# A change to a kernel

A Trainium2 kernel in raw Bass. Each change is traced through the code before it is run; then its result is given, and at the end why.

## The inputs

From the reference program:

~~~python
D_MODEL = 1024
BATCH = 1
SEQ = 256
DEPTH = 2
DEC_BATCH = 8
DEC_SEQ = 1
PAST_LEN = 1024
PAGE_SIZE = 128
N_MIXERS = 4
GROUP_WIDTH = D_MODEL // N_MIXERS
HEAD_DIM = 64
N_GROUP_HEADS = GROUP_WIDTH // HEAD_DIM
MIX_WIDTH = N_MIXERS * GROUP_WIDTH
D_FF = ((8 * D_MODEL // 3 + 127) // 128) * 128
ROPE_THETA = 500000.0
ROPE_DIM = HEAD_DIM // 4
DILATED_PATTERNS = ((128, 1), (512, 4), (2048, 16))
WINDOW_MAX = 2048
FOX_BLOCK = 128
FORGET_BIAS_MEAN = 3.0
GDN_CHUNK = 64
CONV_W = 4
GMLP_CHUNK = 128
NORM_EPS = 1e-6
PROJ_SIZES = (GROUP_WIDTH,) * 3 + (GROUP_WIDTH,) * 3 + (N_GROUP_HEADS,) + (GROUP_WIDTH,) * 4 + (N_GROUP_HEADS,) * 2 + (GROUP_WIDTH,) * 2
PROJ_WIDTH = sum(PROJ_SIZES)
kernel_name = 'hybrid_dilated_fox_gdn_gmlp_decoder_step'
~~~

The reference program's inputs, by name, type and shape:

~~~text
x_prompt: float32 [1, 256, 1024]
x_sample: float32 [8, 1, 1024]
cache_fox_k: float32 [80, 2, 128, 4, 64]
cache_fox_v: float32 [80, 2, 128, 4, 64]
cache_fox_logf: float32 [80, 2, 128, 4]
page_table: int32 [8, 8]
state_swa_k: float32 [8, 2, 1024, 4, 64]
state_swa_v: float32 [8, 2, 1024, 4, 64]
state_gdn_s: float32 [8, 2, 4, 64, 64]
state_gdn_conv: float32 [8, 2, 3, 768]
norm_g: float32 [2, 6, 1024]
w_in: float32 [2, 1024, 3084]
w_out: float32 [2, 1024, 1024]
out_norm_g: float32 [2, 4, 4, 64]
fox_bias: float32 [2, 4]
gdn_conv_w: float32 [2, 4, 768]
gdn_a_log: float32 [2, 4]
gdn_dt_bias: float32 [2, 4]
gmlp_ws: float32 [2, 4, 128, 128]
gmlp_bs: float32 [2, 4, 128]
gmlp_norm_g: float32 [2, 256]
ffn1_gate: float32 [2, 1024, 2816]
ffn1_up: float32 [2, 1024, 2816]
ffn1_down: float32 [2, 2816, 1024]
ffn2_gate: float32 [2, 1024, 2816]
ffn2_up: float32 [2, 1024, 2816]
ffn2_down: float32 [2, 2816, 1024]
~~~

## The kernel

This version passes the check below. Parts that the changes do not touch are left out, as marked.

~~~python
from contextlib import ExitStack
import numpy as np
import concourse.bass as bass
from concourse import mybir
F32 = mybir.dt.float32
F32R = mybir.dt.float32r
I32 = mybir.dt.int32
ALU = mybir.AluOpType
ACT = mybir.ActivationFunctionType
AX = mybir.AxisListType
RMAX = bass.bass_isa.ReduceOp.max
P = 128
D = 1024
KT = D // P
# ... lines 15 to 17 left out
N = L + B
DEPTH = 2
FF = 2816
FT = FF // P
# ... lines 22 to 41 left out
def constants():
# ... lines 43 to 55 left out
    put("mean", np.full((P, P), 1 / D))
# ... lines 57 to 99 left out
PER = {
# ... lines 101 to 105 left out
    "mm_done1": 77, "n_hi": 24, "n_ready": 24, "o_att": 2, "o_hi": 8, "o_mm": 2, "o_turned": 8, "oc_in": 16,
# ... lines 107 to 111 left out
    "slot_ones": 2, "slot_zero": 4, "so": 1, "so_mm": 2, "sq": 48, "ss": 6, "ss_acc": 6, "st": 1, "state_in": 288, "stored": 288,
    "tm_act": 2, "tok_act": 14, "tok_dve": 7, "tt0": 1, "tt_turned": 2, "turned": 21, "up_taken": 44, "v_in0": 704, "v_in1": 704,
    "v_n": 1, "v_new": 1, "v_own": 1, "vn": 2, "vn_mm": 2, "w_hi0": 94, "w_hi1": 94, "w_lo0": 94, "w_lo1": 94, "w_raw0": 752, "w_raw1": 752,
    "x_new": 24, "y_copied": 24, "y_mm0": 6, "y_mm1": 6, "ys0": 6, "ys1": 6, "z_mm0": 6, "z_mm1": 6,
}
def build(nc, io):
    GU_P, DN_P, WI_P, WO_P = FT // 2, KT, 7, 2
    PH = ["gu1", "dn1", "wi", "wo", "gu2", "dn2"]
    PAIRS = dict(zip(PH, [GU_P, DN_P, WI_P, WO_P, GU_P, DN_P]))
    P0 = {n: sum(PAIRS[m] for m in PH[:k]) for k, n in enumerate(PH)}
    INC = {"gu1": 2, "dn1": 1, "wi": 2, "wo": 2, "gu2": 2, "dn2": 1}
    TOTAL = {n: PAIRS[n] * INC[n] - (1 if n == "wi" else 0) for n in PH}
    M0 = {n: sum(TOTAL[m] for m in PH[:k]) for k, n in enumerate(PH)}
    FULL = ((0, 1024), (1024, 2048))
    HALVES = {"gu1": FULL, "dn1": ((0, 768), (768, 1408)), "wi": FULL, "wi_last": ((0, 256), (256, 512)),
              "wo": FULL, "gu2": FULL, "dn2": ((0, 768), (768, 1408))}
    ctx = ExitStack()
    with ctx:
# ... lines 130 to 136 left out
        x = place("x", [P, KT, N])
        const = place("const", [P, NCONST])
        ptab = place("ptab", [1, B * NPG], I32)
        ss_acc = place("ss_acc", [P, N])
# ... lines 141 to 160 left out
        raw = [place(f"raw{s}", [P, 2048]) for s in range(2)]
        whi = [place(f"whi{s}", [P, 2048], F32R) for s in range(2)]
        wlo = [place(f"wlo{s}", [P, 2048], F32R) for s in range(2)]
# ... lines 164 to 185 left out
        yt = place("yt", [P, KT, N], at=k_at)
        sq8 = place("sq8", [P, KT, N], at=k_at + 4 * KT * N)
        v_at = here[0]
        vslot = place("vslot", [P, 2, NKT, GW + 1])
        nhi = place("nhi", [P, KT, N], F32R, at=v_at)
        nlo = place("nlo", [P, KT, N], F32R, at=v_at + 4 * KT * N)
# ... lines 192 to 229 left out
        ps = ctx.enter_context(nc.psum_tensor("ps", [P, 8, 512], F32))
        def C(name, rows_=P):
            a, n = COL[name]
            return const[0:rows_, a:a + n]
# ... lines 234 to 245 left out
        def S(name):
            if name not in sems:
                sems[name] = ctx.enter_context(nc.semaphore(name))
            return sems[name]
        lay = [0]
        def V(name, n, ahead=0):
            return n + PER[name] * (lay[0] + ahead)
        def gain(of, e, t):
            return gains[:, of % 2, 8 * e + t:8 * e + t + 1]
        class Chain:
            def __init__(self, eng, name):
                self.eng, self.name, self.n = eng, name, 0
            def __call__(self, ins):
                ins.then_inc(S(self.name), 1)
                self.n += 1
# ... lines 261 to 266 stand in the diff
                sp.dma_start(const[:, 0:P], io["const"][:, 0:P]).then_inc(S("id_in"), 16)
                for a in range(NT):
                    sp.dma_start(xin[:, a, :], io["x_prompt"][0, a * P:(a + 1) * P, :]).then_inc(S("x_in"), 16)
                sp.dma_start(xin[0:B, 2, :], io["x_sample"].rearrange("b t d -> (b t) d")).then_inc(S("x_in"), 16)
                def load_gains(of):
                    sp.dma_start(gin[0:48, :], io["norm_g"][of].rearrange("i (t p) -> (i t) p", p=P)).then_inc(S("gain_in"), 16)
                load_gains(0)
                for l in range(DEPTH):
                    lay[0] = l
                    def load(name, s, pair, dst, src):
                        if not (isinstance(pair, int) and pair == 0 and l == 0):
                            sp.wait_ge(S(f"w_lo{s}"), V(f"w_lo{s}", 2 * pair))
                        sp.dma_start(dst, src).then_inc(S(f"w_raw{s}"), 16)
                    def wide(s, pair, w, j):
                        load("", s, pair, kt_view(raw[s][:, :], 8),
                             w.rearrange("(k p) m -> p k m", p=P)[:, :, bass.ds(j * 256, 256)])
                    def gu(k, j):
                        base = P0[f"gu{k}"]
                        wide(0, base + j, io[f"ffn{k}_gate"][l], j)
                        wide(1, base + j, io[f"ffn{k}_up"][l], j)
                    def dn(k, j):
                        base = P0[f"dn{k}"]
                        v = io[f"ffn{k}_down"][l].rearrange("(k p) m -> p k m", p=P)
                        for s in range(2):
                            load("", s, base + j, kt_view(raw[s][:, 0:1408], 11), v[:, 11 * s:11 * s + 11, bass.ds(j * P, P)])
# ... lines 292 to 329 left out
                    with sp.Fori(0, DN_P) as j:
                        dn(1, j)
                        pages(j * 3 + 4 * (GU_P - 1), 3)
                    with sp.Fori(0, WI_P - 1) as j:
                        for s in range(2):
                            load("", s, P0["wi"] + j, kt_view(raw[s][:, :], 8),
                                 io["w_in"][l].rearrange("(k p) m -> p k m", p=P)[:, :, bass.ds(j * 512 + s * 256, 256)])
                    for s in range(2):
                        load("", s, P0["wi"] + WI_P - 1, kt_view(raw[s][:, 0:512], 4),
# ... lines 339 to 386 left out
                    for s in range(2):
                        sp.wait_ge(S(f"mm_done{s}"), V(f"mm_done{s}", M0["wo"]))
# ... lines 389 to 444 left out
                    def wo(j, s):
                        load("", s, P0["wo"] + j, kt_view(raw[s][:, :], 8),
                             io["w_out"][l].rearrange("(k p) m -> p k m", p=P)[:, :, j * 512 + s * 256:j * 512 + s * 256 + 256])
                    sp.wait_ge(S("s_red"), V("s_red", 16))
                    wo(0, 0)
# ... lines 450 to 462 left out
                    wo(0, 1)
                    for s in range(2):
                        wo(1, s)
                    if l + 1 < DEPTH:
# ... lines 467 to 469 left out
                    with sp.Fori(0, DN_P) as j:
                        dn(2, j)
# ... lines 472 to 477 left out
                sp.wait_ge(S("stored"), 288 * DEPTH)
            @blk.scalar
            def _(act):
                ch = Chain(act, "act_ch")
                for l in range(DEPTH):
                    lay[0] = l
                    last = lambda n: {"wi": "wi_last"}.get(n, n)
                    def hi(n, j, s, special=None, ahead=0):
                        pair = P0[n] + j
                        act.wait_ge(S(f"w_raw{s}"), V(f"w_raw{s}", 16 * (pair + 1), ahead))
                        done = M0[n] + INC[n] * j
                        if not (isinstance(done, int) and done == 0 and l + ahead == 0):
# ... lines 490 to 495 stand in the diff
                            hi(*nxt, 0)
                        for f in range(2):
                            act.wait_ge(S("gate_taken"), V("gate_taken", 22 * (k - 1) + 2 * j + f + 3))
                            act.activation(s_t[:, f, :], s_t[:, f, :], ACT.Silu).then_inc(S("silu"), 1)
                        if not first:
                            hi(*nxt, 0)
                        for f in range(2):
                            act.wait_ge(S("h_full"), V("h_full", 22 * (k - 1) + 2 * j + f + 1))
# ... lines 504 to 522 stand in the diff
                        ch(act.activation(r, ps[:, 7, 0:N], ACT.Ln, bias=C("eps")))
                        act.activation(r, r, ACT.Exp, scale=-0.5).then_inc(S("rms"), 1)
                    def load_table():
                        act.preload_act_table_set("natural_log_exp_and_others")
                    def pre(e, ahead=0):
                        for t in range(KT):
                            act.wait_ge(S("x_new"), V("x_new", 8 * (e // 2) + t + 1, ahead))
                            act.activation(nhi[:, t, :], x[:, t, :], ACT.Copy, scale=gain(l + ahead, e, t)).then_inc(S("n_hi"), 1)
                            act.activation(sq8[:, t, :], x[:, t, :], ACT.Square).then_inc(S("sq"), 1)
                    if l == 0:
                        act.sem_inc(S("gate_taken"), 2)
# ... lines 534 to 540 stand in the diff
                    act.wait_ge(S("row_in"), V("row_in", 7 * 16))
                    act.activation(mul12[:, 4:8], a_log[:, :], ACT.Exp).then_inc(S("a_exp"), 1)
                    with act.Fori(1, GU_P - 1) as j:
                        gu_step(1, j, ("gu1", j + 1))
                    gu_step(1, GU_P - 1, ("dn1", 0))
                    with act.Fori(0, DN_P // 2 - 1) as q:
# ... lines 547 to 553 stand in the diff
                        hi("wi", j + 1, 0, special=nxt)
                        hi("wi", j + 1, 1, special=nxt)
                    with act.Fori(0, WI_P - 2) as j:
                        wi_step(j, None)
                    wi_step(WI_P - 2, "wi_last")
                    for g in range(7):
                        w = 512 if g < 6 else 12
                        c0 = 0 if g < 6 else P - 12
                        bk = 3 * (g % 2)
                        act.wait_ge(S("turned"), V("turned", 3 * g + 1))
                        act.activation(tok[:, 0, 512 * g:512 * g + w], ps[:, bk, c0:c0 + w], ACT.Copy).then_inc(S("tok_act"), 1)
                        act.wait_ge(S("turned"), V("turned", 3 * g + 3))
                        act.activation(smp[:, 512 * g:512 * g + w], ps[0:B, bk + 2, c0:c0 + w], ACT.Copy).then_inc(S("tok_act"), 1)
# ... lines 567 to 583 left out
                    def probs_out(m):
                        for i, k in enumerate((0, 2)):
                            act.wait_ge(S("p_turned"), V("p_turned", 3 * m + k + 1))
                            act.activation(ptr[:, k, :], ps[:, k, :], ACT.Copy).then_inc(S("ptr_act"), 1)
# ... lines 588 to 601 left out
                    act.activation(ck[:, 0, 0:512], ps[:, 4, :], ACT.Copy).then_inc(S("ck_act"), 1)
                    act.activation(ck[:, 0, 512:896], ps[:, 5, 0:384], ACT.Copy).then_inc(S("ck_act"), 1)
# ... lines 604 to 613 left out
                    act.activation(qkT[:, :, 0:P], ps[:, 4, :].rearrange("p (t n) -> p t n", t=4), ACT.Copy).then_inc(S("qk_act"), 1)
# ... lines 615 to 624 left out
                    act.activation(kqT[:, 0:2, :, 0:P], ps[:, 4, :].rearrange("p (k a n) -> p k a n", k=2, a=2), ACT.Copy).then_inc(S("kq_act"), 1)
                    act.activation(kqT[:, 2, :, 0:P], ps[:, 5, 0:256].rearrange("p (a n) -> p a n", a=2), ACT.Copy).then_inc(S("kq_act"), 1)
                    sample_exp(1)
                    act.wait_ge(S("tt_turned"), V("tt_turned", 2))
                    for t in range(NT):
                        act.activation(tm[:, t, :], ps[:, 4 + t, :], ACT.Copy).then_inc(S("tm_act"), 1)
# ... lines 631 to 657 left out
                    hi("wo", 0, 0)
# ... lines 659 to 662 left out
                    ch(act.activation(small[0:B, 96:104], small[0:B, 96:104], ACT.Ln, bias=C("eps", B), scale=1.0 / HD))
                    act.activation(small[0:B, 96:104], small[0:B, 96:104], ACT.Exp, scale=-0.5).then_inc(S("mix_r"), 1)
                    hi("wo", 0, 1)
                    for t in range(KT):
                        act.wait_ge(S("o_turned"), V("o_turned", t + 1))
                        act.activation(nhi[:, t, :], ps[:, t, 0:N], ACT.Copy).then_inc(S("o_hi"), 1)
                    for j in range(WO_P):
                        nxt = ("wo", 1) if j == 0 else ("gu2", 0)
# ... lines 671 to 679 stand in the diff
                    with act.Fori(1, GU_P - 1) as j:
                        gu_step(2, j, ("gu2", j + 1))
                    gu_step(2, GU_P - 1, ("dn2", 0))
                    with act.Fori(0, DN_P // 2 - 1) as q:
                        dn_pair(2, q, [("dn2", 2 * q + 1), ("dn2", 2 * q + 2)])
# ... lines 685 to 691 stand in the diff
                for t in range(KT):
                    act.wait_ge(S("y_turned"), t + 1)
                    act.activation(xin[:, 0:2, t * P:(t + 1) * P], ps[:, t % 4, 0:L].rearrange("p (a n) -> p a n", a=2), ACT.Copy).then_inc(S("y_taken"), 1)
                    act.activation(xin[0:B, 2, t * P:(t + 1) * P], ps[0:B, t % 4, L:L + P], ACT.Copy).then_inc(S("y_taken"), 1)
            @blk.gpsimd
            def _(pool):
                ch = Chain(pool, "pool_ch")
                pool.memset(gate_in[:, :, :], 0.0).then_inc(S("init"), 1)
                pool.memset(param12[:, :], 0.0).then_inc(S("init"), 1)
                pool.memset(oms[:, :, :], 0.0).then_inc(S("init"), 1)
                pool.memset(cum[:, :], 0.0).then_inc(S("init"), 1)
                for l in range(DEPTH):
                    lay[0] = l
                    tt_ = pool.tensor_tensor
# ... lines 706 to 715 stand in the diff
                    if l:
                        for s in range(2):
                            pool.wait_ge(S(f"mm_done{s}"), V(f"mm_done{s}", 0))
                    pool.memset(cwin[:, :], 0.0).then_inc(S("cw_zero"), 1)
                    for e in range(3):
                        sumsq(e)
                    pool.wait_ge(S("ss_acc"), V("ss_acc", 3))
                    pool.wait_ge(S("x_new"), V("x_new", 16))
                    pool.wait_ge(S("sq"), V("sq", 24))
# ... lines 725 to 727 left out
                    for s in range(2):
                        pool.wait_ge(S(f"mm_done{s}"), V(f"mm_done{s}", M0["wo"]))
# ... lines 730 to 782 left out
                        sumsq(e)
            @blk.vector
            def _(dve):
                ch = Chain(dve, "dve_ch")
                for l in range(DEPTH):
                    lay[0] = l
                    tt2, ts, stt, red = dve.tensor_tensor, dve.tensor_scalar, dve.scalar_tensor_tensor, dve.tensor_reduce
                    def lo(n, j, s, special=None, ahead=0):
# ... lines 791 to 796 stand in the diff
                            dve.wait_ge(S("mm_done0"), V("mm_done0", M0[n] + 2 * j + f + 1))
                            tt2(s_t[:, f, :], ps[:, f, 0:N], r_pre, ALU.mult).then_inc(S("gate_taken"), 1)
                        lo(*nxt, 0)
                        for f in range(2):
                            dve.wait_ge(S("mm_done1"), V("mm_done1", M0[n] + 2 * j + f + 1))
                            tt2(h_t[:, f, :], ps[:, 2 + f, 0:N], r_pre, ALU.mult).then_inc(S("up_taken"), 1)
                            dve.wait_ge(S("silu"), V("silu", 22 * (k - 1) + 2 * j + f + 1))
                            dve.wait_ge(S("up_taken"), V("up_taken", 22 * (k - 1) + 2 * j + f + 3))
                            tt2(h_t[:, f, :], s_t[:, f, :], h_t[:, f, :], ALU.mult).then_inc(S("h_full"), 1)
                            dve.wait_ge(S("h_hi"), V("h_hi", 22 * (k - 1) + 2 * j + f + 1))
                            at = bass.ds(2 * j + f, 1)
                            tt2(hlo[:, at, :].rearrange("p o n -> p (o n)"), h_t[:, f, :],
                                hhi[:, at, :].rearrange("p o n -> p (o n)").bitcast(F32), ALU.subtract).then_inc(S("h_ready"), 1)
                        lo(*nxt, 1)
                    def rsqrt_of(e):
# ... lines 812 to 820 stand in the diff
                                next_lo(e, t - 1)
                        next_lo(e, KT - 1)
                    def next_lo(e, t):
                        if e < 5:
                            lo_n(e + 1, t)
                        elif l + 1 < DEPTH:
                            lo_n(0, t, ahead=1)
                    def lo_n(e, t, ahead=0):
                        dve.wait_ge(S("n_hi"), V("n_hi", 8 * (e // 2) + t + 1, ahead))
                        dve.wait_ge(S("x_new"), V("x_new", 8 * (e // 2) + t + 1, ahead))
                        stt(nlo[:, t, :], x[:, t, :], gain(l + ahead, e, t), nhi[:, t, :].bitcast(F32), ALU.mult, ALU.subtract).then_inc(S("n_ready"), 1)
# ... lines 832 to 839 left out
                    if l == 0:
                        dve.sem_inc(S("up_taken"), 2)
                        dve.sem_inc(S("pd_taken"), 2)
                        dve.sem_inc(S("pa_taken"), 2)
                        take_gains(0)
                        for t in range(KT):
                            dve.wait_ge(S("x_turned"), t + 1)
                            dve.tensor_copy(x[:, t, :], ps[:, t, 0:N]).then_inc(S("x_new"), 1)
                            if t:
# ... lines 849 to 855 stand in the diff
                    dve.wait_ge(S("par_turned"), V("par_turned", 2))
                    tt2(wst[:, :, :], ps[:, 5, :].rearrange("p (g t) -> p g t", g=H), C("upto").unsqueeze(1).broadcast_to([P, H, P]), ALU.mult).then_inc(S("par_taken"), 1)
                    dve.tensor_copy(bst[:, :], ps[:, 6, 0:H]).then_inc(S("par_taken"), 1)
                    dve.tensor_copy(cwt[:, :, :], ps[:, 4, 64:92].rearrange("p (t j) -> p t j", j=4)).then_inc(S("par_taken"), 1)
                    dve.wait_ge(S("a_exp"), V("a_exp", 1))
                    ch(ts(mul12[:, 4:8], mul12[:, 4:8], -1.0, None, ALU.mult))
                    ch(dve.memset(mul12[:, 0:4], -1.0))
                    ch(dve.memset(mul12[:, 8:12], -1.0))
                    with dve.Fori(1, GU_P - 1) as j:
                        gu_step(1, j, ("gu1", j + 1))
                    gu_step(1, GU_P - 1, ("dn1", 0))
                    with dve.Fori(1, DN_P) as j:
# ... lines 868 to 875 stand in the diff
                            dve.wait_ge(S("mm_done0"), V("mm_done0", M0["wi"] + 2 * j + i + 1))
                            tt2(proj[:, bass.ds(4 * j + i, 1), :].rearrange("p o n -> p (o n)"), ps[:, i, 0:N], r_pre, ALU.mult).then_inc(S("pa_taken"), 1)
                        lo("wi", j + 1, 0, special=nxt)
                        for i in range(2):
                            dve.wait_ge(S("mm_done1"), V("mm_done1", M0["wi"] + 2 * j + i + 1))
                            tt2(proj[:, bass.ds(4 * j + 2 + i, 1), :].rearrange("p o n -> p (o n)"), ps[:, 2 + i, 0:N], r_pre, ALU.mult).then_inc(S("pd_taken"), 1)
                        lo("wi", j + 1, 1, special=nxt)
# ... lines 883 to 885 left out
                    dve.wait_ge(S("mm_done1"), V("mm_done1", M0["wi"] + TOTAL["wi"]))
# ... lines 887 to 903 left out
                    def rope(src, parts, t, cos, sin, w):
# ... lines 905 to 908 left out
                        if t:
                            for u in range(t):
                                aa, bb = a[:, u], b[:, u]
                                cc, ss = up(cos)[:, u], up(sin)[:, u]
                                tt2(tmp[0][:, u], aa, cc, ALU.mult)
                                tt2(tmp[1][:, u], bb, ss, ALU.mult)
                                tt2(tmp[2][:, u], bb, cc, ALU.mult)
                                ch(tt2(tmp[3][:, u], aa, ss, ALU.mult))
                                tt2(aa, tmp[0][:, u], tmp[1][:, u], ALU.subtract)
# ... lines 918 to 920 left out
                        else:
# ... lines 922 to 925 left out
                            tt2(a, tmp[0], tmp[1], ALU.subtract)
# ... lines 927 to 957 left out
                    tt2(eg[:, 2, :].rearrange("p (t k) -> p t k", t=2), tot, cg, ALU.subtract).then_inc(S("cum_sb"), 1)
# ... lines 959 to 993 left out
                    for t in range(NT):
                        for h in range(H):
                            ins = stt(dt_[:, t, h * P:(h + 1) * P], ps[:, 6 + t, h * P:(h + 1) * P], cum[:, 8 * t + 4 + h:8 * t + 5 + h], C("causal"), ALU.subtract, ALU.add)
# ... lines 997 to 1023 left out
                    def sample_shift(j):
# ... lines 1025 to 1028 left out
                        tt2(two[:, :, 0:FOX_PG, :], two[:, :, 0:FOX_PG, :], pmax_all[:, :, 0, :].unsqueeze(2).broadcast_to([P, 2, FOX_PG, H]), ALU.subtract)
                        tt2(two[:, :, FOX_PG:NPAGE, :], two[:, :, FOX_PG:NPAGE, :],
                            pmax_all[:, :, 1, :].unsqueeze(2).broadcast_to([P, 2, SWA_PG, H]), ALU.subtract).then_inc(S("s13"), 1)
# ... lines 1032 to 1140 left out
                    tt2(h8(tt[:, :, :]), wide("ident"), h8(tt[:, :, :]), ALU.subtract).then_inc(S("tt0"), 1)
# ... lines 1142 to 1146 left out
                    def state_value():
                        dve.wait_ge(S("sg"), V("sg", 1))
                        dve.wait_ge(S("sk_mm"), V("sk_mm", 1))
                        ch(stt(v64[:, :], ps[:, 6, 0:HD], eb, v64[:, :], ALU.mult, ALU.subtract))
                        ts(v64[:, :], v64[:, :], gb[:, 1:2], None, ALU.mult).then_inc(S("v_new"), 1)
                    def state_new():
                        dve.wait_ge(S("sk_prod"), V("sk_prod", 2))
                        stt(state[:, :, :], state[:, :, :], eb, skp[:, :, :], ALU.mult, ALU.subtract).then_inc(S("s_state"), 1)
# ... lines 1155 to 1160 left out
                    for k, b in enumerate(LEVELS):
# ... lines 1162 to 1167 left out
                        for t in range(NT):
# ... lines 1169 to 1171 left out
                            if k < len(LEVELS) - 1:
                                tt2(part(tm[:, t, :], 0), part(tm[:, t, :], 0), part(ps[:, 3 * t + 1, :], 0), ALU.subtract)
                            tt2(part(tt[:, t, :], 1), part(tt[:, t, :], 1), part(ps[:, 3 * t + 2, :], 1), ALU.subtract).then_inc(S(f"lev{t}"), 1)
# ... lines 1175 to 1187 left out
                    tt2(kb_n[:, 0, :], ck[:, 1, COFF + 2 * GW:COFF + 3 * GW], kb_n[:, 0, :], ALU.subtract).then_inc(S("rhs1"), 1)
# ... lines 1189 to 1225 left out
                    smp_square(0, 512)
                    lo("wo", 0, 0)
                    dve.wait_ge(S("mix_r"), V("mix_r", 7))
                    smp_scale(0, 512)
                    tt2(smp_o[:, 0:512], smp_o[:, 0:512], og[0:B, 0:512], ALU.mult).then_inc(S("mixed"), 1)
                    for t in range(KT):
                        dve.wait_ge(S("o_hi"), V("o_hi", t + 1))
                        tt2(nlo[:, t, :], ps[:, t, 0:N], nhi[:, t, :].bitcast(F32), ALU.subtract).then_inc(S("mix_ready"), 1)
# ... lines 1234 to 1242 stand in the diff
                    gu_step(2, GU_P - 1, ("dn2", 0))
                    if l + 1 < DEPTH:
                        take_gains(l + 1)
                    with dve.Fori(1, DN_P) as j:
# ... lines 1247 to 1255 stand in the diff
                    lay[0] = l
                    mm, tr = pe.matmul, pe.transpose
                    def three(out, s, woff, hi_, lo_, first, last):
                        wh, wl = whi[s][:, woff:woff + P], wlo[s][:, woff:woff + P]
                        mm(out, wh, hi_, start=first, stop=False)
                        mm(out, wh, lo_, start=False, stop=False)
                        return mm(out, wl, hi_, start=False, stop=last)
                    def split_ready(n, j, s, part):
                        pe.wait_ge(S(f"w_lo{s}"), V(f"w_lo{s}", 2 * (P0[n] + j) + part + 1))
                    def wide_chunk(n, j, s, banks, free):
                        for i in range(2):
                            free(i)
                            for k in range(KT):
                                if i == 0 and k in (0, 4):
                                    split_ready(n, j, s, k // 4)
                                ins = three(ps[:, banks[i], 0:N], s, k * 256 + i * P, nhi[:, k, :], nlo[:, k, :], k == 0, k == KT - 1)
                            ins.then_inc(S(f"mm_done{s}"), 1)
                    def by_tile(n, sem, base):
                        for k in range(KT):
                            pe.wait_ge(S(sem), V(sem, base + max(k + 1, 2)))
                            if k in (0, 4):
                                split_ready(n, 0, 0, k // 4)
                            for i in range(2):
                                ins = three(ps[:, i, 0:N], 0, k * 256 + i * P, nhi[:, k, :], nlo[:, k, :], k == 0, k == KT - 1)
                                if k == KT - 1:
                                    ins.then_inc(S("mm_done0"), 1)
                    def keep_busy(n):
# ... lines 1283 to 1299 stand in the diff
                    def gu_step(k, j):
                        n = f"gu{k}"
                        wide_chunk(n, j, 0, (0, 1), lambda i: pe.wait_ge(S("gate_taken"), V("gate_taken", 22 * (k - 1) + 2 * j + i + 1)))
                        wide_chunk(n, j, 1, (2, 3), lambda i: pe.wait_ge(S("up_taken"), V("up_taken", 22 * (k - 1) + 2 * j + i + 1)))
                    def dn_pair(k, q):
                        n, e = f"dn{k}", {1: 1, 2: 5}[k]
                        for m in range(2):
                            j = 2 * q + m
                            pe.wait_ge(S("sq"), V("sq", 8 * e + j - 1))
                            for s in range(2):
                                for kk in range(11):
                                    if kk in (0, 6):
                                        split_ready(n, j, s, kk // 6)
                                    t = 11 * s + kk
                                    ins = three(ps[:, 4 + m, 0:N], s, kk * P, hhi[:, t, :], hlo[:, t, :], t == 0, t == FT - 1)
# ... lines 1315 to 1321 stand in the diff
                    if l == 0:
                        pe.wait_ge(S("id_in"), 16)
                        turn_gains(0)
                        pe.wait_ge(S("x_in"), 48)
                        for t in range(KT):
                            if t == 6:
                                pe.wait_ge(S("gain_taken"), 1)
                            for a in range(NT):
# ... lines 1330 to 1332 left out
                    else:
                        keep_busy("gu1")
                    first_pair("gu1", 0)
# ... lines 1336 to 1348 left out
                    ss(1)
# ... lines 1350 to 1352 left out
                    keep_busy("wi")
                    first_pair("wi", 2)
                    with pe.Fori(1, WI_P - 1) as j:
                        wide_chunk("wi", j, 0, (0, 1), lambda i: pe.wait_ge(S("pa_taken"), V("pa_taken", 2 * j + i + 1)))
                        wide_chunk("wi", j, 1, (2, 3), lambda i: pe.wait_ge(S("pd_taken"), V("pd_taken", 2 * j + i + 1)))
                    pe.wait_ge(S("pa_taken"), V("pa_taken", 2 * (WI_P - 1) + 1))
                    for s in range(2):
                        for k in range(4):
                            if k in (0, 2):
                                split_ready("wi", WI_P - 1, s, k // 2)
                            t = 4 * s + k
                            ins = three(ps[:, 0, 0:N], s, k * P, nhi[:, t, :], nlo[:, t, :], t == 0, t == KT - 1)
# ... lines 1365 to 1384 left out
                    mm(dec, C("after"), lfs, start=True, stop=False)
                    v3 = lambda ap: ap.rearrange("p (q g) -> p q g", g=NPG)
                    for s in range(1, NPG):
                        mm(v3(dec)[:, :, 0:NPG - s], ones, v3(lfs)[:, :, s:NPG], start=False, stop=False, skip_group_check=True)
                    def scores(m, q, k):
                        for h in range(H):
                            p0 = 64 * (h % 2)
                            qh, kh = q(h // 2)[p0:p0 + 64], k(h // 2)[p0:p0 + 64]
                            if m == 0:
                                mm(ps[:, h, 0:3 * P], ident, C("fox_mask"), start=True, stop=False)
                            for a, b, qt in ((0, P, 0), (P, 3 * P, 1)):
                                ins = mm(ps[:, h, a:b], qh[:, qt * P:qt * P + P], kh[:, 0:b - a], start=(m == 1), stop=(m == 1), skip_group_check=(m == 0))
# ... lines 1397 to 1401 left out
                    mm(ps[:, 5, 0:8], C("upto"), gate[:, 0, 0:8], start=True, stop=True)
                    mm(ps[:, 5, 8:12], ones, gate[:, 0, 0:4], start=True, stop=False)
                    mm(ps[:, 5, 8:12], C("upto"), gate[:, 1, 0:4], start=False, stop=True)
                    mm(ps[:, 5, 12:16], C("upto"), gate[:, 1, 4:8], start=True, stop=True)
                    mm(ps[:, 5, 16:20], ones, gate[:, 0, 4:8], start=True, stop=True)
                    mm(ps[:, 5, 20:24], ones, gate[:, 1, 4:8], start=True, stop=True).then_inc(S("gate_mm"), 1)
                    pe.wait_ge(S("lf_sb"), V("lf_sb", 2))
                    mm(dec, C("ones", B), own_lf, start=False, stop=True).then_inc(S("dec_mm"), 1)
# ... lines 1410 to 1415 left out
                    for h in range(H):
                        ins = mm(ps[:, h, 0:3 * P], hr(h), rows[:, 0:3 * P], start=False, stop=True)
                    ins.then_inc(S("scores"), 1)
                    pe.wait_ge(S("lf_sb"), V("lf_sb", 3))
                    for t in range(NT):
                        for h in range(H):
                            ins = mm(ps[:, 6 + t, h * P:(h + 1) * P], hr(h), rows[:, (3 + t) * P:(4 + t) * P], start=True, stop=True)
# ... lines 1423 to 1429 left out
                    def values(m, c0):
                        pe.wait_ge(S("ptr_act"), V("ptr_act", 2 * (m + 1)))
                        pe.wait_ge(S("ptr_dve"), V("ptr_dve", m + 1))
                        for h in range(H):
# ... lines 1434 to 1436 left out
                            mm(o0, ptr[:, 0, hs], v(0), start=True, stop=True)
                            mm(o1, ptr[:, 1, hs], v(0), start=True, stop=False)
                            ins = mm(o1, ptr[:, 2, hs], v(1), start=False, stop=True)
# ... lines 1440 to 1453 left out
                    def spread_max(j):
                        pe.wait_ge(S("max_diag"), V("max_diag", j + 1))
                        mm(ps[:, 7, 384:400], C("ones", 16), top[:, 0:16], start=True, stop=True).then_inc(S("s_max_all"), 1)
                    def sample_values(j):
# ... lines 1458 to 1466 left out
                        for g in range(NPG + 1):
                            for m, own_page in ((0, NPG), (1, CACHE_T)):
                                if g > own_page:
                                    continue
                                for i in range(2):
                                    u = 2 * (j % 2) + i
                                    out = ps[orow(m, i):orow(m, i) + H, 7, 0:GW + 1]
                                    if g < own_page:
                                        mm(out, s13[:, u, FOX_PG * m + g, :], vslot[:, i, NPG * m + g, :], start=(g == 0), stop=False)
                                    else:
                                        ins = mm(out, s13[0:B, u, FOX_PG * m + g, :], v_own[:, m, :], start=False, stop=True)
# ... lines 1478 to 1511 left out
                    for t in range(NT):
                        for g in range(H):
                            ins = mm(ps[:, 3, t * GW + g * HD:t * GW + (g + 1) * HD], wst[:, g, :], tok[:, t, VD + g * HD:VD + (g + 1) * HD], start=True, stop=True)
# ... lines 1515 to 1519 left out
                    for t in range(NT):
                        if t:
                            pe.wait_ge(S("oms"), V("oms", 2))
                        for h in range(H):
                            p0, a = 64 * (h % 2), h // 2
                            ins = mm(ps[:, (4, 6)[t] + h % 2, (h // 2) * 256:(h // 2) * 256 + 256], kqT[p0:p0 + 64, 0, a, t * P:(t + 1) * P],
# ... lines 1526 to 1533 left out
                    def state_mm(k):
                        pe.wait_ge(S("sk"), V("sk", k + 1))
                        mm(ps[:, 6, 0:HD], C("same_state"), sk_r[:, :], start=True, stop=True).then_inc(S("sk_mm"), 1)
                    def to_tokens(bank, pairs):
                        pe.wait_ge(S("oms"), V("oms", pairs[-1] + 1))
                        for m in range(2):
                            for j in pairs:
                                c = m * (B // 2) + j
                                ins = mm(ps[0:B, bank, (1 - m) * GW:(2 - m) * GW], C("to_token", OROWS)[:, c * B:(c + 1) * B], oms[:, j, :], start=(j == pairs[0]), stop=(j == pairs[-1]))
                        ins.then_inc(S("so_mm"), 1)
                    for k in range(len(LEVELS)):
                        for t in range(NT):
# ... lines 1546 to 1552 left out
                            for h in range(H):
                                hs = slice(h * P, (h + 1) * P)
                                ins = mm(ps[:, 3 * t, hs], at_[:, t, hs], tm[:, t, hs], start=True, stop=True)
# ... lines 1556 to 1563 left out
                        for t in range(NT):
# ... lines 1565 to 1567 left out
                            for h in range(H):
                                hs = slice(h * P, (h + 1) * P)
                                if k < len(LEVELS) - 1:
                                    mm(ps[:, 3 * t + 1, hs], tt[:, t, hs], ys[:, t, hs], start=True, stop=True)
                                ins = mm(ps[:, 3 * t + 2, hs], ys[:, t, hs], tt[:, t, hs], start=True, stop=True)
# ... lines 1573 to 1582 left out
                    def new_values(t, rhs):
                        for h in range(H):
                            ins = mm(ps[:, 0, hd(h)], tt[:, t, hp(h)], rhs[:, hd(h)], start=True, stop=True)
                        ins.then_inc(S("vn_mm"), 1)
                    def out_state(t):
                        pe.wait_ge(S("vn"), V("vn", t + 1))
                        for h in range(H):
                            mm(ps[:, 1, hd(h)], qkt[:, t, hp(h)], vn[:, t, hd(h)], start=True, stop=True)
                        for h in range(H):
                            p0, a = 64 * (h % 2), h // 2
                            ins = mm(ps[p0:p0 + 64, 2, a * HD:(a + 1) * HD], kd[:, t, hd(h)], vn[:, t, hd(h)], start=True, stop=True)
# ... lines 1594 to 1597 left out
                    for kind in (1, 2):
                        for h in range(H):
                            p0, a = 64 * (h % 2), h // 2
                            c = P * (kind - 1) + a * HD
                            ins = mm(ps[:, 3 + h % 2, c:c + HD], kqT[p0:p0 + 64, kind, a, P:L], st_s[p0:p0 + 64, a, :], start=True, stop=True)
# ... lines 1603 to 1611 left out
                    for t in range(KT):
# ... lines 1613 to 1615 left out
                    def free_y(j, s):
                        return lambda i: pe.wait_ge(S("sq"), V("sq", 24 + 4 * j + 2 * s + i - 3)) if j else None
                    by_tile("wo", "mix_ready", 0)
                    wide_chunk("wo", 0, 1, (2, 3), free_y(0, 1))
                    for s in range(2):
                        wide_chunk("wo", 1, s, (2 * s, 2 * s + 1), free_y(1, s))
                    ss(3)
                    keep_busy("gu2")
                    first_pair("gu2", 4)
                    with pe.Fori(1, GU_P) as j:
                        gu_step(2, j)
                    if l + 1 < DEPTH:
# ... lines 1628 to 1631 left out
                    ss(5)
                for t in range(KT):
                    pe.wait_ge(S("x_new"), 8 + PER["x_new"] * DEPTH - KT + t + 1)
# ... lines 1635 to 1642 left out
_OUTS = {
    "y_prompt": (1, L, D), "y_sample": (B, 1, D),
    "fox_k_prompt": (1, DEPTH, L, H, HD), "fox_v_prompt": (1, DEPTH, L, H, HD), "fox_logf_prompt": (1, DEPTH, L, H),
    "fox_k_sample": (B, DEPTH, 1, H, HD), "fox_v_sample": (B, DEPTH, 1, H, HD), "fox_logf_sample": (B, DEPTH, 1, H),
    "swa_k_prompt": (1, DEPTH, L, H, HD), "swa_v_prompt": (1, DEPTH, L, H, HD),
    "swa_k_sample": (B, DEPTH, 1, H, HD), "swa_v_sample": (B, DEPTH, 1, H, HD),
    "gdn_s_prompt": (1, DEPTH, H, HD, HD), "gdn_conv_prompt": (1, DEPTH, 3, 768),
    "gdn_s_sample": (B, DEPTH, H, HD, HD), "gdn_conv_sample": (B, DEPTH, 3, 768),
    "gmlp_v_sample": (B, DEPTH, 1, GW),
# ... lines 1652 to 1669 left out
~~~

## The check

Each version is built for the chip and then run in the instruction-level simulator with its race detector on. The run must end, and the outputs must be finite and agree with the reference within bounds. A version can fail by a data race, a semaphore race, a deadlock, NaN or inf, wrong values, a read of memory that it has not written, or a refusal by the build. The simulator fills memory that was never written with NaN and refuses most reads of bytes that still belong to an earlier tile. The race detector takes semaphore waits and drains, with what follows from them, as order. Queue order serves between TensorE's matmuls and transposes, except in the row-tile case below; on another engine it does not order a compute instruction's write after an earlier compute instruction's read, whatever the distance. It also counts as data races, when nothing orders them, two engines on one PSUM bank and 32-partition quadrant, reads included; two matmuls from different row tiles of one tiling mode into one bank and quadrant; and two Pool instructions in which different Q7 cores both read or both write the same 16 partitions, the cores being counted from each operand's start partition. A wait on an engine's compute instruction covers its earlier compute instructions. Most reads of SBUF or PSUM bytes last written under another tensor's name are refused, padding included.

## Change 1, to the kernel above

~~~diff
--- before.py
+++ after.py
@@ -261,6 +261,8 @@
                 self.eng.wait_ge(S(self.name), self.n)
         def kt_view(ap, k):
             return ap.rearrange("p (k m) -> p k m", k=k)
+        def columns(w, i):
+            return kt_view(w[:, :], KT)[:, :, i * P:(i + 1) * P]
         with nc.Block() as blk:
             @blk.sync
             def _(sp):
@@ -490,6 +492,11 @@
                             act.wait_ge(S(f"mm_done{s}"), V(f"mm_done{s}", done, ahead))
                         for a, b in HALVES[special or n]:
                             act.activation(whi[s][:, a:b], raw[s][:, a:b], ACT.Copy).then_inc(S(f"w_hi{s}"), 1)
+                    def hi_first(n, i, ahead=0):
+                        act.wait_ge(S("w_raw1"), V("w_raw1", 16 * (P0[n] + 1), ahead))
+                        if M0[n] or l + ahead:
+                            act.wait_ge(S("mm_done1"), V("mm_done1", M0[n], ahead))
+                        act.activation(columns(whi[1], i), columns(raw[1], i), ACT.Copy).then_inc(S("w_hi1"), 1)
                     def gu_step(k, j, nxt, first=False):
                         n = f"gu{k}"
                         if first:
@@ -504,19 +511,33 @@
                             act.activation(hhi[:, bass.ds(2 * j + f, 1), :].rearrange("p o n -> p (o n)"),
                                            h_t[:, f, :], ACT.Copy).then_inc(S("h_hi"), 1)
                         hi(*nxt, 1)
-                    def evac_y(n, e, t, bank, s, i):
+                    def copy_y(t, bank):
                         act.activation(yt[:, bass.ds(t, 1), :].rearrange("p o n -> p (o n)"), ps[:, bank, 0:N], ACT.Copy).then_inc(S("y_copied"), 1)
+                    def square_y(t, bank):
                         act.activation(sq8[:, bass.ds(t, 1), :].rearrange("p o n -> p (o n)"), ps[:, bank, 0:N], ACT.Square).then_inc(S("sq"), 1)
                     def dn_pair(k, q, nxt, ahead=0):
-                        n, e = f"dn{k}", {1: 1, 2: 5}[k]
+                        n = f"dn{k}"
                         for m in range(2):
                             j = 2 * q + m
+                            at_end = m == 1 and isinstance(q, int)
                             if nxt[m]:
                                 hi(*nxt[m], 0, ahead=ahead * m)
                             act.wait_ge(S("mm_done1"), V("mm_done1", M0[n] + j + 1))
-                            evac_y(n, e, j, 4 + m, 1, 0)
-                            if nxt[m]:
-                                hi(*nxt[m], 1, ahead=ahead * m)
+                            if at_end:
+                                square_y(j, 4 + m)
+                                branch_end({1: 1, 2: 5}[k], 4 + m, nxt[m], ahead)
+                            else:
+                                copy_y(j, 4 + m)
+                                square_y(j, 4 + m)
+                                if nxt[m]:
+                                    hi(*nxt[m], 1, ahead=ahead * m)
+                    def branch_end(e, bank, nxt, ahead=0):
+                        if nxt:
+                            hi_first(nxt[0], 0, ahead)
+                        rms_of(e)
+                        copy_y(KT - 1, bank)
+                        if nxt:
+                            hi_first(nxt[0], 1, ahead)
                     def rms_of(e):
                         act.wait_ge(S("ss"), V("ss", e + 1))
                         r = ps[:, 6, 0:N] if e % 2 else r_pre
@@ -534,7 +555,8 @@
                         act.wait_ge(S("gain_taken"), 1)
                         pre(0)
                         hi("gu1", 0, 0)
-                        hi("gu1", 0, 1)
+                        for i in range(2):
+                            hi_first("gu1", i)
                         act.wait_ge(S("const_in"), 48)
                     rms_of(0)
                     gu_step(1, 0, ("gu1", 1), first=True)
@@ -547,7 +569,6 @@
                         dn_pair(1, q, [("dn1", 2 * q + 1), ("dn1", 2 * q + 2)])
                     load_table()
                     dn_pair(1, DN_P // 2 - 1, [("dn1", DN_P - 1), ("wi", 0)])
-                    rms_of(1)
                     pre(2)
                     rms_of(2)
                     def wi_step(j, nxt):
@@ -671,9 +692,12 @@
                         for s in range(2):
                             for i in range(2):
                                 act.wait_ge(S(f"mm_done{s}"), V(f"mm_done{s}", M0["wo"] + 2 * j + i + 1))
-                                evac_y("wo", 3, 4 * j + 2 * s + i, 2 * s + i, s, i)
-                            hi(*nxt, s)
-                    rms_of(3)
+                                if (j, s, i) != (WO_P - 1, 1, 1):
+                                    copy_y(4 * j + 2 * s + i, 2 * s + i)
+                                square_y(4 * j + 2 * s + i, 2 * s + i)
+                            if (j, s) != (WO_P - 1, 1):
+                                hi(*nxt, s)
+                    branch_end(3, 3, ("gu2", 0))
                     pre(4)
                     rms_of(4)
                     gu_step(2, 0, ("gu2", 1), first=True)
@@ -685,7 +709,6 @@
                     load_table()
                     more = l + 1 < DEPTH
                     dn_pair(2, DN_P // 2 - 1, [("dn2", DN_P - 1), ("gu1", 0) if more else None], ahead=1)
-                    rms_of(5)
                     if more:
                         act.wait_ge(S("gain_taken"), l + 2)
                         pre(0, ahead=1)
@@ -706,10 +729,11 @@
                     def sumsq(e):
                         pool.wait_ge(S("sq"), V("sq", 8 * e + 2))
                         ch(tt_(ss_acc[:, :], sq8[:, 0, :], sq8[:, 1, :], ALU.add))
-                        for t in range(2, KT):
+                        tiles = KT - e % 2
+                        for t in range(2, tiles):
                             pool.wait_ge(S("sq"), V("sq", 8 * e + t + 1))
                             ins = tt_(ss_acc[:, :], ss_acc[:, :], sq8[:, t, :], ALU.add)
-                            if t < KT - 1:
+                            if t < tiles - 1:
                                 ch(ins)
                             else:
                                 ins.then_inc(S("ss_acc"), 1)
@@ -791,6 +815,9 @@
                         for i, (a, b) in enumerate(HALVES[special or n]):
                             dve.wait_ge(S(f"w_hi{s}"), V(f"w_hi{s}", 2 * (P0[n] + j) + i + 1, ahead))
                             tt2(wlo[s][:, a:b], raw[s][:, a:b], whi[s][:, a:b].bitcast(F32), ALU.subtract).then_inc(S(f"w_lo{s}"), 1)
+                    def lo_first(n, i, ahead=0):
+                        dve.wait_ge(S("w_hi1"), V("w_hi1", 2 * P0[n] + i + 1, ahead))
+                        tt2(columns(wlo[1], i), columns(raw[1], i), columns(whi[1], i).bitcast(F32), ALU.subtract).then_inc(S("w_lo1"), 1)
                     def gu_step(k, j, nxt):
                         n = f"gu{k}"
                         for f in range(2):
@@ -812,9 +839,10 @@
                         dve.wait_ge(S("rms"), V("rms", e + 1))
                     def post(e):
                         rsqrt_of(e)
-                        dve.wait_ge(S("y_copied"), V("y_copied", 8 * (e // 2 + 1)))
                         for t in range(KT):
-                            u = ps[:, 4 + t % 2, 0:N]
+                            if t in (0, KT - 1):
+                                dve.wait_ge(S("y_copied"), V("y_copied", 8 * (e // 2) + (KT if t else KT - 1)))
+                            u = ps[:, (4, 7)[t % 2], 0:N]
                             ch(stt(u, yt[:, t, :], gain(l, e, t), ps[:, 6, 0:N], ALU.mult, ALU.mult))
                             tt2(x[:, t, :], x[:, t, :], u, ALU.add).then_inc(S("x_new"), 1)
                             if t:
@@ -849,7 +877,8 @@
                                 lo_n(0, t - 1)
                         lo_n(0, KT - 1)
                         lo("gu1", 0, 0)
-                        lo("gu1", 0, 1)
+                        for i in range(2):
+                            lo_first("gu1", i)
                         dve.wait_ge(S("const_in"), 48)
                     rsqrt_of(0)
                     gu_step(1, 0, ("gu1", 1))
@@ -868,8 +897,9 @@
                         lo("dn1", j, 0)
                         lo("dn1", j, 1)
                     lo("wi", 0, 0)
-                    lo("wi", 0, 1)
+                    lo_first("wi", 0)
                     post(1)
+                    lo_first("wi", 1)
                     rsqrt_of(2)
                     def wi_step(j, nxt):
                         for i in range(2):
@@ -1234,9 +1264,10 @@
                     lo("wo", 0, 1)
                     for s in range(2):
                         lo("wo", 1, s)
-                    for s in range(2):
-                        lo("gu2", 0, s)
+                    lo("gu2", 0, 0)
+                    lo_first("gu2", 0)
                     post(3)
+                    lo_first("gu2", 1)
                     rsqrt_of(4)
                     with dve.Fori(0, GU_P - 1) as j:
                         gu_step(2, j, ("gu2", j + 1))
@@ -1247,9 +1278,11 @@
                         lo("dn2", j, 0)
                         lo("dn2", j, 1)
                     if l + 1 < DEPTH:
-                        for s in range(2):
-                            lo("gu1", 0, s, ahead=1)
+                        lo("gu1", 0, 0, ahead=1)
+                        lo_first("gu1", 0, ahead=1)
                     post(5)
+                    if l + 1 < DEPTH:
+                        lo_first("gu1", 1, ahead=1)
             @blk.tensor
             def _(pe):
                 for l in range(DEPTH):
@@ -1283,17 +1316,20 @@
                         for part in range(2):
                             split_ready(n, 0, 0, part)
                         for _ in range(24):
-                            mm(ps[:, 3, 0:N], whi[0][:, 0:P], whi[0][:, P:P + N], start=True, stop=True)
+                            mm(ps[:, 5 if n == "gu2" else 3, 0:N], whi[0][:, 0:P], whi[0][:, P:P + N], start=True, stop=True)
                     def first_pair(n, e):
                         for k in range(KT):
                             pe.wait_ge(S("n_ready"), V("n_ready", 8 * (e // 2) + max(k + 1, 3 if e == 0 and l == 0 else 1)))
                             for s, i in ((0, 0), (0, 1), (1, 0)):
-                                if k in (0, 4) and i == 0:
-                                    split_ready(n, 0, s, k // 4)
+                                if (s, i) == (0, 0) and k in (0, 4):
+                                    split_ready(n, 0, 0, k // 4)
+                                if s == 1 and k == 0:
+                                    split_ready(n, 0, 1, 0)
                                 ins = three(ps[:, 2 * s + i, 0:N], s, k * 256 + i * P, nhi[:, k, :], nlo[:, k, :], k == 0, k == KT - 1)
                                 if k == KT - 1:
                                     ins.then_inc(S(f"mm_done{s}"), 1)
                         ss(e)
+                        split_ready(n, 0, 1, 1)
                         for k in range(KT):
                             ins = three(ps[:, 3, 0:N], 1, k * 256 + P, nhi[:, k, :], nlo[:, k, :], k == 0, k == KT - 1)
                         ins.then_inc(S("mm_done1"), 1)
@@ -1315,7 +1351,11 @@
                                 ins.then_inc(S(f"mm_done{s}"), 1)
                     def ss(e):
                         pe.wait_ge(S("ss_acc"), V("ss_acc", e + 1))
-                        mm(ps[:, 7, 0:N], C("mean"), ss_acc[:, :], start=True, stop=True).then_inc(S("ss"), 1)
+                        ins = mm(ps[:, 7, 0:N], C("mean"), ss_acc[:, :], start=True, stop=e % 2 == 0)
+                        if e % 2:
+                            pe.wait_ge(S("sq"), V("sq", 8 * (e + 1)))
+                            ins = mm(ps[:, 7, 0:N], C("mean"), sq8[:, KT - 1, :], start=False, stop=True)
+                        ins.then_inc(S("ss"), 1)
                     def turn_gains(of):
                         pe.wait_ge(S("gain_in"), 16 * (of + 1))
                         tr(ps[:, 6, L + B:L + B + 48], gin[0:48, :], C("ident", 48)[:, 0:48]).then_inc(S("gain_turned"), 1)
~~~

### Trace

1. Hunks in order.
 - `columns(w, i)`: view `[P, 8, 128]` of a 2048-wide slot buffer.
 - ACT `hi_first`: splits slot 1 of a phase's first pair by column half; sems `w_raw1`, `mm_done1`, `w_hi1`.
 - ACT `copy_y`, `square_y`, `branch_end`: the last tile's copy moves behind `rms_of`; touches yt, sq8, banks 3 and 5, `y_copied`, `sq`.
 - ACT start: `hi_first("gu1", i)`. `rms_of(1)`, `rms_of(3)` and `rms_of(5)` move into `branch_end`.
 - ACT wo loop: the last tile squares only; `hi("gu2", 0, 1)` goes.
 - Pool `sumsq`: 7 tiles for odd e.
 - DVE `lo_first`; `post` with a split `y_copied` wait and banks 4 and 7; `lo_first` half 1 after each post.
 - PE `keep_busy` on bank 5 for gu2; new `split_ready` places; `ss` with a second matmul for odd e.

2. Column halves. Bytes read by PE for s=1, i=0 are `k * 256 + 0` to `+127`; `columns(.,0)` covers exactly these for k=0..7. i=1 reads `k * 256 + P`, covered by `columns(.,1)`. gu1, wi and gu2 first pairs use FULL 2048 buffers, so the view is whole. The DVE operands are all SBUF, and whi is bitcast to F32 as before. Nothing unwritten is read once the waits hold.

3. Do those waits hold? `split_ready(n, 0, 1, 0)` waits `w_lo1` ≥ 2·P0+1, given by `lo_first(n, 0)`; that waits `w_hi1` ≥ 2·P0+1, from `hi_first(n, 0)`. Before the bank 3 matmuls, `split_ready(n, 0, 1, 1)` waits 2·P0+2. Two increments per pair remain, so 94 per layer stands. In `first_pair` the order (0,0),(0,1),(1,0) puts the slot 1 wait at k=0 before its first matmul.

4. May slot 1 be overwritten too soon? `hi_first` waits `mm_done1` ≥ M0[n], all earlier phases' slot 1 groups. For gu1 at l=0, M0 and l+ahead are 0, and there is no earlier user. wlo is written after `w_hi1`, so it inherits that order. raw[1] is reloaded only at `w_lo1` ≥ 2·pair, meaning both halves were read by DVE, and ACT's reads precede `w_hi1`. Covered.

5. `branch_end` selection: `at_end` needs m == 1 and an int q. The loop q is a register; the direct call has q = 3, so j = 7 = KT-1, bank 5. In the wo loop the skipped copy is (1,1,1): t = 7, bank 3, and `branch_end(3, 3, ("gu2", 0))` makes it. `hi(*nxt, s)` is skipped only for (1,1), so `hi("gu2",0,0)` stays. With ahead=1 `hi_first` gets ahead; at the last layer nxt is None and both calls are dropped, as are DVE's.

6. Sum of squares. Odd e: Pool adds tiles 0..6, its last wait `sq` ≥ 8e+7, one `ss_acc` increment at t=6. PE adds `sq8[:, KT - 1, :]` after `sq` ≥ 8(e+1), which is the eighth square. start=True stop=False, then start=False stop=True, on the same columns of bank 7, back to back, gives the accumulation. `ss` is incremented once, on the second. Both operands come from F32 tensors in SBUF. Mean over 8 tiles is retained.

7. Can sq8[7] be overwritten while PE reads it? The next writer is ACT's `pre`, after `rms_of(e)`, which waited `ss` from that matmul. Tiles 0..6 are released by Pool through `ss_acc`, then `ss`. ss_acc itself is rewritten when `sq` ≥ 8(e+1)+2, again after that wait. Ordered.

8. yt and `y_copied`. `copy_y` calls are 8 per branch, in ACT order, tile 7 last. DVE at t=0 waits 8·(e//2)+7, and at t=7 waits 8·(e//2)+8. The late copy writes yt[7] while DVE reads yt[0..6]: disjoint. The previous post's read of yt[7] is long before, through `x_new` in `pre`.

9. PSUM in `post`. Does the late copy collide? For e=1 and 5 ACT reads bank 5 and DVE writes 4 and 7; for e=3 ACT reads bank 3. Bank 4's ACT reads (tile 6) precede `rms`, which DVE waits for. Bank 7: PE's write is followed by `ss`, ACT's Ln reads it, then `rms`; DVE follows. Bank 6 is written by ACT before `rms`.

10. Who touches bank 7 after DVE? The next `ss`, even e, waits `ss_acc`, which needs the eighth square of `pre`, which waits `x_new` for tile 7, given by the last reader of u. Also u alternates: at t+1 the write follows the x_new(t) wait in `lo_n(t-1)`. At the final post no `lo_n` runs, but `ch(stt)` of trip t waits on a DVE instruction behind tt2(t-1), so it covers that read. The second bank is new but alternation is the same.

11. `keep_busy("gu2")` in bank 5: would bank 3 have met the late copy? Yes, hence the move. In bank 5 the last printed readers are `o_hi` and `mix_ready` on ps[:, 5]; `by_tile` waits all 8 `mix_ready`, each behind `o_hi`. `post(3)` does not use bank 5. Bank 3 is next written in `first_pair` after `split_ready(n,0,1,1)`, whose chain runs `lo_first(1)` ← `hi_first(1)` ← `copy_y(7, 3)` on ACT. For wi and gu1 `keep_busy` is in bank 3 while the copy reads 5.

12. Bank 5 after e=5: at the next layer the parameter transposes of gu1 use banks 4 to 6. Any issued after `first_pair` also stand behind `split_ready(n,0,1,1)`. The three lines between `ss(1)` and `keep_busy("wi")` are left out; whether they touch PSUM cannot be seen.

13. Deadlock? ACT: square 7, hi_first 0, wait `ss`, copy, hi_first 1, `pre`. `ss` needs Pool and PE, neither needing DVE's post. DVE: lo_first 0, post; its t=7 wait needs only ACT's copy, which precedes `pre`. lo_first 1 needs hi_first 1, before `pre`. PE in `first_pair`: `ss(2)` needs Pool and `pre(2)`, then half 1 from DVE after post. SP's next slot 1 load waits `w_lo1`, later than before, but post needs no such load. No cycle.

14. Weighing. The riskiest accesses are DVE's in bank 7 and ACT's late read of bank 3 or 5. The former closes by `rms` ahead and `x_new` → `sq` → `ss_acc` behind; the latter by the bank 5 `keep_busy` and `split_ready(n, 0, 1, 1)`. No fault was found in printed lines; the left-out lines near `ss(1)` are the remaining doubt. The forecast is a pass.

Verdict before the run: it passes the check (chance of passing: 86 in 100).

### Result

The version passed the check. It also gave the right result on a Trainium2 chip.

## Why change 1 passed

A near version failed with a data race:

~~~text
PsumBankConflict: PSUM bank conflict (core 0): Activation READ(ps) and the earlier PE WRITE(ps) both use PSUM bank 3, partitions 0-31, and nothing orders them: the earlier instruction is PE instruction #3017 and engine Activation is only synchronized with PE instructions through #2993.
Prior Instruction I-8931 :  PE Matmult out=[dt.float32@ps_set+1536:[[4096, 128], [1, 264]]] in=[dt.float32r@whi0_74_set+128:[[2048, 128], [1, 264]], dt.float32r@whi0_74_set:[[2048, 128], [1, 128]]] start_tensor_calc=True stop_tensor_calc=True tile_size=(128, 128) tile_position=(0, 0) 
[cut]
~~~

From that version to this one:

~~~diff
--- before.py
+++ after.py
@@ -1317,5 +1317,5 @@
                             split_ready(n, 0, 0, part)
                         for _ in range(24):
-                            mm(ps[:, 3, 0:N], whi[0][:, 0:P], whi[0][:, P:P + N], start=True, stop=True)
+                            mm(ps[:, 5 if n == "gu2" else 3, 0:N], whi[0][:, 0:P], whi[0][:, P:P + N], start=True, stop=True)
                     def first_pair(n, e):
                         for k in range(KT):
~~~

The easiest place to break is the tail of the "wo" branch. ACT now runs `square_y` on tile 7, `hi_first`, `rms_of(3)`, and only then `copy_y(KT - 1, bank)`, with bank 3. PE meanwhile finishes `ss(3)` and enters `keep_busy("gu2")`. That helper waits only for `split_ready(n, 0, 0, part)`, slot 0, which DVE supplies by `lo("gu2", 0, 0)` before `post(3)`. Nothing there waits for the late copy.

In the near version the 24 dummy matmuls wrote bank 3. The message names a PE write there with `whi0` as both operands, #3017, against an ACT read, with ACT synchronized through #2993. The gap is 24, so #2993 is likely the last matmul of `ss(3)` and #3017 the last dummy one. The printed part of the message does not name the ACT instruction; by the printed code it is that copy, ACT's only read of bank 3 in the layer after `rms_of(3)` has waited for `ss(3)`.

`5 if n == "gu2" else 3` removes the overlap. Bank 5 is free: `by_tile` has waited for all eight `mix_ready`, and `post` uses banks 4, 7 and 6. The real write of bank 3 in `first_pair` follows `split_ready(n, 0, 1, 1)`, which leads back through `lo_first` and `hi_first` to the copy. For "wi" and "gu1" the late copy reads bank 5, so bank 3 serves there. The rule, two engines on one bank and quadrant, comes from the check and the Trainium skill's PSUM page.

The trace in hindsight. Step 11 decided it: it asked "would bank 3 have met the late copy?" and closed it with the move to bank 5; the near run confirms that conflict. Steps 9 and 10 closed the other new PSUM use, bank 7. Step 12 rested on left-out lines between `ss(1)` and `keep_busy("wi")` and on where the parameter transposes are issued; the pass settles both for the simulator, and the separate chip run shows right values there.

To carry over. When a PSUM read is moved later past a signal that the matmul engine uses, list every later matmul into that bank, dummy ones included, and find for each the wait that covers the moved read.
